# A change to a kernel

A Trainium2 kernel in Tile. Each change is traced through the code before it is run; then its result is given, and at the end why.

## The inputs

From the reference program:

~~~python
D_MODEL = 1024
BATCH = 1
SEQ = 512
DEPTH = 1
N_HEADS_A = 8
N_KV_HEADS_A = 2
HEAD_DIM_A = 64
IDX_HEADS = 8
IDX_DIM = 64
TOPK_MAX = 256
Q_BLOCK = 128
CONV_CH = 512
CONV_WIDTH = 31
N_MEM = 256
MEM_HEADS = 4
MEM_HEAD_DIM = 128
N_BRANCHES = 3
N_GROUPS = 4
EXPERTS_PER_GROUP = 8
N_EXPERTS = N_GROUPS * EXPERTS_PER_GROUP
TOP_K_INNER = 2
D_FF_EXPERT = 256
ROPE_THETA = 10000.0
EPS = 1e-6
SPLIT_SIZES = (
    N_HEADS_A * HEAD_DIM_A,
    N_KV_HEADS_A * HEAD_DIM_A,
    N_KV_HEADS_A * HEAD_DIM_A,
    IDX_HEADS * IDX_DIM,
    IDX_DIM,
    IDX_HEADS,
    2 * CONV_CH,
    MEM_HEADS * MEM_HEAD_DIM,
    N_BRANCHES * D_MODEL,
)
IN_COLS = sum(SPLIT_SIZES)
kernel_name = "hybrid_dsa_conformer_memory_hiermoe"
_drawn_inputs = setup_inputs
def setup_inputs(seed: int = 0) -> dict:
    key = jax.random.key(seed)
    ks = jax.random.split(key, 28)
    f32 = jnp.float32
    L = DEPTH
    def nrm(k, shape, fan_in):
        return jax.random.normal(k, shape, f32) * (fan_in ** -0.5)
    def gain(k, shape):
        return 1.0 + 0.05 * jax.random.normal(k, shape, f32)
    def small(k, shape, s):
        return s * jax.random.normal(k, shape, f32)
    return {
        "x": jax.random.normal(ks[0], (BATCH, SEQ, D_MODEL), f32),
        "mem": jax.random.normal(ks[1], (BATCH, N_MEM, D_MODEL), f32),
        "g_mix": gain(ks[2], (L, D_MODEL)),
        "w_in": nrm(ks[3], (L, D_MODEL, IN_COLS), D_MODEL),
        "b_gate": small(ks[4], (L, N_BRANCHES * D_MODEL), 0.02),
        "g_qa": gain(ks[5], (L, HEAD_DIM_A)),
        "g_ka": gain(ks[6], (L, HEAD_DIM_A)),
        "g_idx_k": gain(ks[7], (L, IDX_DIM)),
        "conv_w": nrm(ks[8], (L, CONV_WIDTH, 1, CONV_CH), CONV_WIDTH),
        "conv_b": small(ks[9], (L, CONV_CH), 0.02),
        "ln_g": gain(ks[10], (L, CONV_CH)),
        "ln_b": small(ks[11], (L, CONV_CH), 0.02),
        "g_mem": gain(ks[12], (L, D_MODEL)),
        "w_mem_kv": nrm(ks[13], (L, D_MODEL, 2 * MEM_HEADS * MEM_HEAD_DIM), D_MODEL),
        "g_qm": gain(ks[14], (L, MEM_HEAD_DIM)),
        "g_km": gain(ks[15], (L, MEM_HEAD_DIM)),
        "w_br_a": nrm(ks[16], (L, N_HEADS_A * HEAD_DIM_A, D_MODEL), N_HEADS_A * HEAD_DIM_A),
        "w_br_b": nrm(ks[17], (L, CONV_CH, D_MODEL), CONV_CH),
        "w_br_m": nrm(ks[18], (L, MEM_HEADS * MEM_HEAD_DIM, D_MODEL), MEM_HEADS * MEM_HEAD_DIM),
        "w_o": nrm(ks[19], (L, D_MODEL, D_MODEL), D_MODEL),
        "g_ffn": gain(ks[20], (L, D_MODEL)),
        "w_rg": nrm(ks[21], (L, D_MODEL, N_GROUPS), D_MODEL),
        "b_rg": small(ks[22], (L, N_GROUPS), 0.01),
        "w_re": nrm(ks[23], (L, D_MODEL, N_EXPERTS), D_MODEL),
        "b_re": small(ks[24], (L, N_EXPERTS), 0.01),
        "w_up": nrm(ks[25], (L, N_EXPERTS, D_MODEL, 2 * D_FF_EXPERT), D_MODEL),
        "w_down": nrm(ks[26], (L, N_EXPERTS, D_FF_EXPERT, D_MODEL), D_FF_EXPERT),
    }
def setup_inputs(seed=0):
    import zlib
    import numpy as np
    out = dict(_drawn_inputs(seed))
    spreads = {}
    factors = {'b_gate': 6.985,
     'g_qa': 3.334,
     'g_ka': 4.107,
     'ln_b': 11.698,
     'g_mem': 3.831,
     'g_qm': 5.763,
     'g_km': 5.743,
     'b_rg': 10.811,
     'b_re': 14.3,
     'conv_b': 6.149,
     'ln_g': 4.329,
     'g_ffn': 3.533}
    for name, (base, spread) in spreads.items():
        noise = np.random.default_rng([zlib.crc32(name.encode()), seed]).standard_normal(out[name].shape)
        drawn = base * np.exp(spread * noise) if base else spread * noise
        out[name] = __import__('jax').numpy.asarray(drawn.astype(out[name].dtype))
    for name, factor in factors.items():
        out[name] = (out[name] * factor).astype(out[name].dtype)
    return out
~~~

## The kernel

This version passes the check below. Parts that the changes do not touch are left out, as marked.

~~~python
from contextlib import ExitStack
import numpy as np
import concourse.bass as bass
import concourse.tile as tile
from concourse import mybir
F32 = mybir.dt.float32
F32R = mybir.dt.float32r
F16 = mybir.dt.float16
BF16 = mybir.dt.bfloat16
I32 = mybir.dt.int32
U32 = mybir.dt.uint32
AF = mybir.ActivationFunctionType
ALU = mybir.AluOpType
AX = mybir.AxisListType
PSUM = bass.MemoryType.PSUM
DRAM = bass.MemoryType.DRAM
P = 128
D = 1024
S = 512
NT = S // P
KD = D // P
NH = 8
HD = 64
CC = 512
CW = 31
NM = 256
MH = 4
NG = 4
EPG = 8
NE = 32
FF = 256
NW = NE // 2
CAP = 64
EPS = 1e-6
BIG = 1.0e30
GONE = -3.0e38
ENGS = (mybir.EngineType.Pool, mybir.EngineType.Activation, mybir.EngineType.PE,
        mybir.EngineType.DVE, mybir.EngineType.SP)
C_OFF = {}
_n = 0
for _name, _w in (("ones", P), ("iota", P), ("iota32", NE), ("pri", NG), ("tok", NT),
                  ("ident", P), ("tri", P), ("diag", P), ("cos", NT * 32), ("sin", NT * 32)):
    C_OFF[_name] = (_n, _n + _w)
    _n += _w
C_KEEP = C_OFF["ident"][0]
C_COLS = _n
S_OFF = {}
_n = 0
for _name, _w in (("g_mix", KD), ("g_mem", KD), ("b_gate", 24), ("conv_b", 4), ("ln_g", 4), ("ln_b", 4),
                  ("g_qm", 1), ("g_km", 1), ("conv_w", 4 * CW), ("g_qa", HD), ("g_k", 3 * HD),
                  ("g_ffn", KD), ("b_r", 36), ("w_r", KD * 36), ("pad", 1)):
    S_OFF[_name] = (_n, _n + _w)
    _n += _w
S_COLS = _n
W_KEYS = ([(n, c) for c in range(4) for n in ("cg", "ca", "qm")] + [(n, k) for n in ("kv", "wo") for k in range(KD)]
          + [("pj", b, c) for b in range(3) for c in range(4)] + [("gt", b, c) for b in range(3) for c in range(8)]
          + [("rkv", i) for i in range(3)] + [(n, i) for n in ("rqi", "rqa") for i in range(4)])
RING = 3
RING_A = 9
RING_B = 6
SPLIT = 3
RINGS = (("w3", RING_B), ("w1", RING_A), ("ot", 4), ("mg", 4), ("w", RING), ("wh", SPLIT), ("wl", SPLIT), ("xc", 2),
         ("hw", 3), ("hx", 2), ("wg", 1), ("s5", 2))
CONV_LOW = 1500
TOPK_LOW = 900
def build(nc, tc, I, O, dbg=None):
    V, A, G, T, SY = nc.vector, nc.scalar, nc.gpsimd, nc.tensor, nc.sync
    es = ExitStack()
    with es:
        cpool = es.enter_context(tc.tile_pool(name="cpool", bufs=1))
        wpool = es.enter_context(tc.tile_pool(name="wpool", bufs=RING))
        spool = es.enter_context(tc.tile_pool(name="spool", bufs=SPLIT))
        mpool = es.enter_context(tc.tile_pool(name="mpool", bufs=1))
        dpool = es.enter_context(tc.tile_pool(name="dpool", bufs=1, space=DRAM))
        h2d = dpool.tile([S, D], F32, name="h2d")
        def mark(label):
            if dbg and hasattr(dbg, "mark"):
                dbg.mark(label)
        xt0 = [mpool.tile([P, D], F32, name=f"x{t}", tag="mg", bufs=4) for t in range(NT)]
        p1a, p1b, pps = ExitStack(), ExitStack(), ExitStack()
        hp = es.enter_context(tc.tile_pool(name="hp", bufs=1, side="right"))
        bp = p1b.enter_context(tc.tile_pool(name="bp", bufs=1, side="right"))
        gp = p1a.enter_context(tc.tile_pool(name="gp", bufs=1))
        cst = cpool.tile([P, C_KEEP], F32, name="cst")
        csg = gp.tile([P, C_COLS - C_KEEP], F32, name="csg")
        sm = gp.tile([P, S_COLS], F32, name="sm")
        A.dma_start(sm[:, 0:2 * KD], I["sm"][:, 0:2 * KD])
        C = {k: cst[:, a:b] if b <= C_KEEP else csg[:, a - C_KEEP:b - C_KEEP] for k, (a, b) in C_OFF.items()}
        Q = {k: sm[:, a:b] for k, (a, b) in S_OFF.items()}
        ident = C["ident"]
        identr = cpool.tile([P, P], F32R, name="identr")
        tri16 = cpool.tile([P, 2 * P], BF16, name="tri16")
        nhalf = cpool.tile([P, 16], F32, name="nhalf")
        G.memset(nhalf, -0.5)
        def small(name, n, dt=F32, tag="small", bufs=16):
            return cpool.tile([P, n], dt, name=name, tag=tag, bufs=bufs)
        def split_into(wh, wl, w):
            A.copy(wh, w)
            V.tensor_sub(wl, w, wh.bitcast(F32))
        def raw_w(*key):
            w = wpool.tile([P, 1024], F32, name="w", tag="w")
            SY.dma_start(w, I["wp"][W_KEYS.index(key)])
            return w
        def split_w(w, n=1024):
            wh = spool.tile([P, 1024], F32R, name="wh", tag="wh")
            wl = spool.tile([P, 1024], F32R, name="wl", tag="wl")
            split_into(wh[:, :n], wl[:, :n], w[:, :n])
            return wh, wl
        def next_w(*key, n=1024):
            return split_w(raw_w(*key), n)
        def rsqrt(out, src, mul, add):
            V.tensor_scalar(out, src, mul, add, op0=ALU.mult, op1=ALU.add)
            G.tensor_tensor(out, out, nhalf[:, :out.shape[1]], op=ALU.pow)
        def evac_split(hi, lo, ps, scale=None):
            if scale is None:
                A.copy(hi, ps)
                V.tensor_sub(lo, ps, hi.bitcast(F32))
            else:
                A.activation(hi, ps, AF.Copy, scale=scale)
                V.scalar_tensor_tensor(lo, ps, scale, hi.bitcast(F32), op0=ALU.mult, op1=ALU.subtract)
        def mm3(ps, ah, al, bh, bl, first, last):
            T.matmul(ps, ah, bh, start=first, stop=False)
            T.matmul(ps, ah, bl, start=False, stop=False)
            T.matmul(ps, al, bh, start=False, stop=last)
        pp = pps.enter_context(tc.tile_pool(name="pp", bufs=1, space=PSUM))
        def mmt(name="mm"):
            return pp.tile([P, 512], F32, name=name, tag="mm", bufs=3)
        def pvt(name="pv"):
            return pp.tile([P, 512], F32, name=name, tag="pv", bufs=1)
        def sct(name="sc"):
            return pp.tile([P, 512], F32, name=name, tag="sc", bufs=2)
        def trt(dt=F32):
            return pp.tile([P, 512], dt, name="tr", tag="tr", bufs=2)
        BUFS = dict(A=8, B=8, gt=8, y=4, pt=5, ph=2, pl=2, ms=4)
        def g2(tag, name, dt=F32, shape=(P, 512)):
            pool = bp if tag in ("A", "B") else gp
            return pool.tile(list(shape), dt, name=name, tag=tag, bufs=BUFS[tag])
        def h_pairs(name):
            hi, lo = [], []
            for k in range(KD):
                if k >= 3:
                    x2 = hp.tile([P, 1024], F32R, name=f"{name}{k}", tag="hw" if k < 6 else "hx", bufs=3 if k < 6 else 2)
                    hi.append(x2[:, 0:512])
                    lo.append(x2[:, 512:1024])
                    continue
                tags = ("xh", "xl") if k < 2 else ("th", "ah")
                hi.append(hp.tile([P, 512], F32R, name=f"{name}h{k}", tag=tags[0], bufs=2 if k < 2 else 1))
                lo.append(hp.tile([P, 512], F32R, name=f"{name}l{k}", tag=tags[1], bufs=2 if k < 2 else 1))
            return hi, lo
        def ot_pair(name):
            return [[hp.tile([P, 2, S], F32R, name=f"{name}{v}{i}", tag="ot", bufs=4) for i in range(2)] for v in "hl"]
        conv_w = gp.tile([P, 4 * CW], F32, name="conv_wh")
        bgate = gp.tile([P, 24], F32, name="bgate")
        lng = gp.tile([P, 8], F32, name="lng")
        gqk = gp.tile([P, 1], F32, name="gqk")
        b_r = cpool.tile([P, 36], F32, name="b_r")
        gwr = cpool.tile([P, KD * 36], F32, name="gwr")
        def rope_tables(g, name):
            t = gp.tile([P, NT, 4, 32], F32, name=name)
            cos = C["cos"].rearrange("p (t d) -> p t d", t=NT)
            sin = C["sin"].rearrange("p (t d) -> p t d", t=NT)
            g1 = g[:, None, 0:32].to_broadcast([P, NT, 32])
            g2_ = g[:, None, 32:64].to_broadcast([P, NT, 32])
            V.tensor_mul(t[:, :, 0, :], cos, g1)
            V.tensor_mul(t[:, :, 1, :], sin, g2_)
            V.tensor_mul(t[:, :, 2, :], cos, g2_)
            V.tensor_mul(t[:, :, 3, :], sin, g1)
            return t
        def sum_sq(ss, xt, on_act, tag="ms"):
            junk = g2(tag, "junk", BF16, (P, D))
            if on_act:
                A.activation(junk, xt, AF.Square, accum_out=ss)
            else:
                V.tensor_tensor_reduce(junk, xt, xt, scale=1.0, scalar=0.0, op0=ALU.mult, op1=ALU.add, accum_out=ss)
        mark("mem kv")
        kv_raw = [raw_w("kv", 0)]
        mx = [hp.tile([P, D], F32, name=f"m{i}", tag=("hx", "hw")[i // 2], bufs=2 + i // 2) for i in range(4)]
# ... lines 178 to 189 left out
        def transpose_x():
            for k in range(KD):
                ps = (trt if k % 2 == 0 else sct)()
                for t in range(NT):
                    T.transpose(ps[:, t * P:(t + 1) * P], xn[2 * t + k // 4][:, (k % 4) * P:(k % 4 + 1) * P], ident)
                evac_split(hh[k], hl[k], ps, Q["g_mix"][:, k:k + 1])
# ... lines 196 to 250 left out
        def cm_unit(ps, wh, wl, rh=None, rl=None):
            rh, rl = rh or hh, rl or hl
            n = len(rh)
            for a, b in ((wh, rh), (wl, rh), (wh, rl)):
                for k in range(n):
                    T.matmul(ps, a[:, k * P:(k + 1) * P], b[k], start=(a is wh and b is rh and k == 0),
                             stop=(b is rl and k == n - 1))
        mark("conv")
        U = [gp.tile([P, CW - 1 + S], F32, name=f"u{c}", tag="u", bufs=4) for c in range(4)]
        Y = [None] * 4
        def conv_tap(c, j):
            w = conv_w[:, c * CW + j:c * CW + j + 1]
            if j == 0:
                Y[c] = g2("y", f"y{c}")
                V.tensor_scalar(Y[c], U[c][:, 0:S], w, Q["conv_b"][:, c:c + 1], op0=ALU.mult, op1=ALU.add)
            else:
                V.scalar_tensor_tensor(Y[c], U[c][:, j:j + S], w, Y[c], op0=ALU.mult, op1=ALU.add)
# ... lines 268 to 286 left out
        V.tensor_copy(tri16[:, P:2 * P], C["ones"])
# ... lines 288 to 294 left out
        QM, PM = {}, {}
# ... lines 296 to 335 left out
        def mem_s2(h):
            pts = PM.pop(h)
            pv = pvt("pvm")
            for b in range(2):
                ps = trt()
                for t in range(NT):
                    o = (t % 2) * 256 + b * P
                    T.transpose(ps[:, t * P:(t + 1) * P], pts[t // 2][:, o:o + P], ident)
                ph, pl = g2("ph", "pmh", F32R), g2("pl", "pml", F32R)
                evac_split(ph, pl, ps)
                mm3(pv, vmh[b][:, h * P:(h + 1) * P], vml[b][:, h * P:(h + 1) * P], ph, pl, b == 0, b == 1)
            evac_split(omh[h // 2][:, h % 2, :], oml[h // 2][:, h % 2, :], pv)
        def gate_unit(b, c):
            ps = mmt("gate")
            cm_unit(ps, *next_w("gt", b, c))
            t = g2("gt", "gt")
            A.activation(t, ps, AF.Tanh, scale=0.5, bias=bgate[:, b * 8 + c:b * 8 + c + 1])
            return t
        MG = [None] * 4
        def merged(c):
            if MG[c // 2] is None:
                MG[c // 2] = mpool.tile([P, 1024], F32, name=f"mg{c // 2}", tag="mg", bufs=4)
            return MG[c // 2][:, (c % 2) * 512:(c % 2 + 1) * 512]
# ... lines 359 to 430 left out
        wix = gp.tile([P, 32], F32, name="wix")
# ... lines 432 to 484 left out
        QI = {}
# ... lines 486 to 491 left out
        def idx_scores(t):
            n = (t + 1) * P
            sc = gp.tile([P, CW - 1 + S], F32, name=f"score{t}", tag="u", bufs=4)[:, 0:n]
# ... lines 495 to 510 left out
        def topk(t):
            with tc.high_priority(offset=-TOPK_LOW):
                for r in range(16):
                    v8 = small(f"v8{t}", 8, tag="v8", bufs=4)
                    V.max(v8, sel[t])
                    V.match_replace(sel[t], v8, sel[t], GONE)
                V.tensor_scalar(sel[t], sel[t], GONE * 0.5, -BIG, op0=ALU.is_gt, op1=ALU.mult)
# ... lines 518 to 523 left out
        rsa = gp.tile([P, 32], F32, name="rsa")
        raws = tm_group(512, 2, range(NT), "rqa")
        QA = {}
# ... lines 527 to 553 left out
        rs = pvt("rs")
# ... lines 555 to 568 left out
        PA = {}
        def a_s1(t, kv):
# ... lines 571 to 576 left out
            for h in range(4):
# ... lines 578 to 582 left out
                V.tensor_tensor_reduce(pt[:, 0:n], s[:, 0:n], mask, scale=1.0, scalar=GONE, op0=ALU.add,
                                       op1=ALU.max, accum_out=m[:, h:h + 1])
                V.scalar_tensor_tensor(m[:, h:h + 1], m[:, h:h + 1], -1.0, rs[:, h:h + 1], op0=ALU.mult, op1=ALU.mult)
                A.activation(pt[:, 0:n], pt[:, 0:n], AF.Exp, scale=rs[:, h:h + 1], bias=m[:, h:h + 1],
                             accum_out=l[:, h:h + 1])
                V.reciprocal(l[:, h:h + 1], l[:, h:h + 1])
                if h < 4:
                    V.tensor_scalar_mul(pt[:, 0:n], pt[:, 0:n], l[:, h:h + 1])
                else:
                    A.activation(pt[:, 0:n], pt[:, 0:n], AF.Copy, scale=l[:, h:h + 1])
                pts.append(pt)
            PA[t, kv] = pts
        def a_s2(t, kv):
            pts = PA.pop((t, kv))
            pv = pvt("pva")
            for b in range(t + 1):
# ... lines 599 to 632 left out
        mark("w_o")
        p1a.close()
        p1b.close()
        ea = es.enter_context(tc.tile_pool(name="ea", bufs=1, reuse_waits="tile"))
        rp = es.enter_context(tc.tile_pool(name="rp", bufs=1, side="right", reuse_waits="tile"))
        def pair(j):
            e = (j // EPG) * 2 * EPG + j % EPG
            return e, e + EPG
        seq = []
        for j in range(NW + 1):
            if j < NW:
                seq += [(e, c) for c in range(4) for e in pair(j)]
            if j >= 1:
                seq += [(e, 4 + f) for f in range(2) for e in pair(j - 1)]
        pools = dict(ot=hp, hw=hp, hx=hp, w3=rp, xc=rp, w1=ea, w=wpool, wh=spool, wl=spool, s5=ea, wg=ea, mg=mpool)
        slots = [tag for tag, n in RINGS for _ in range(n)]
        bufs = {tag: slots.count(tag) for tag in slots}
        fetched, used = [], [0]
        def fetch(count, behind=None):
            for n in range(len(fetched), min(len(fetched) + count, len(seq))):
                tag = slots[n % len(slots)]
                w = pools[tag].tile([P, 1024], F32, name="we", tag=tag, bufs=bufs[tag])
                if behind is not None and tag == "s5":
                    G.tensor_copy(w[:, 0:1], behind[:, 0:1])
                e, c = seq[n]
                SY.dma_start(w, I["we"][e, c])
                fetched.append(w)
        def expert_raw(e, c):
            n = used[0]
            assert seq[n] == (e, c)
            used[0] += 1
            if len(fetched) <= n:
                fetch(n + 1 - len(fetched))
            w, fetched[n] = fetched[n], None
            return w
        def eat(tag, name, bufs=1, dt=F32):
            return ea.tile([P, 1024], dt, name=name, tag=tag, bufs=bufs)
        x_v = I["xt"].rearrange("k p n -> p k n")
        X = []
        for c in range(KD // 2):
            xt = rp.tile([P, 2, S], F32, name=f"xr{c}", tag="xc", bufs=2)
            SY.dma_start(xt, x_v[:, 2 * c:2 * c + 2])
            X.append(xt)
        wo_raw = [raw_w("wo", c) for c in range(KD)]
        gB = eat("wg", "gB")
        A.dma_start(gB, I["gf"].to_broadcast([P, D]))
        out_v = O["out"][0:S, :].rearrange("(t p) d -> p t d", p=P)
        h2d_v = h2d.rearrange("(t p) d -> p t d", p=P)
        fetch(RING_B + RING_A + 4 + 4)
        lg = sct("lg")
        zz = eat("s4a", "zz")
        G.memset(zz[:, 0:148], 0.0)
        T.matmul(lg[:, 0:148], zz[:, 0:P], zz[:, 0:148], start=True, stop=False)
        lists = pvt("lists")
        def back(c, xs):
            ps = trt()
            for t in range(NT):
                T.transpose(ps[:, t * P:(t + 1) * P], xs[:, t * P:(t + 1) * P], ident)
            ys = eat("s5", "x1t", 2)
            if c < KD - 2:
                A.activation(xs[:, 512:1024], ps, AF.Square)
                V.reduce_sum(sqs[:, :, c], xs[:, 512:1024].rearrange("p (t d) -> p t d", t=NT), axis=AX.X)
            A.copy(ys[:, 0:512], ps)
            g = gB[:, None, c * P:(c + 1) * P].to_broadcast([P, NT, P])
            V.tensor_mul(ys[:, 512:1024].rearrange("p (t d) -> p t d", t=NT), ps.rearrange("p (t d) -> p t d", t=NT), g)
            y3 = ys.rearrange("p (s t d) -> p s t d", s=2, t=NT)
            A.dma_start(h2d_v[:, :, c * P:(c + 1) * P], y3[:, 1])
            A.dma_start(out_v[:, :, c * P:(c + 1) * P], y3[:, 0])
        sqs = ea.tile([P, NT, KD], F32, name="sqs")
        XS = [None] * KD
        for c in range(KD + 1):
            if c < KD:
                ps = mmt("wo")
                wh, wl = split_w(wo_raw[c])
                for k in range(KD):
                    mm3(ps, wh[:, k * P:(k + 1) * P], wl[:, k * P:(k + 1) * P], mgh[k], mgl[k], k == 0, k == KD - 1)
                xs = eat(("s4a", "s4b")[c % 2], "x1c", 1 + c % 2)
                V.tensor_add(xs[:, 0:512], ps, X[c // 2][:, c % 2])
                if c >= KD - 2:
# ... lines 712 to 729 left out
        scr, taken = eat("wg", "scratch"), [0]
        def r3(name, *dims, at=None, dt=F32):
            n = int(np.prod(dims))
            if at is None:
                at = taken[0]
                taken[0] += n
            assert at + n <= 1024
            t_ = scr[:, at:at + n]
            if dt is not F32:
                t_ = t_.bitcast(dt)
            ax = " ".join(f"a{i}" for i in range(len(dims)))
            return t_, t_.rearrange(f"p ({ax}) -> p {ax}", **{f"a{i}": d_ for i, d_ in enumerate(dims)})
        rs = small("rsx", NT)
        V.scalar_tensor_tensor(rs, lg[:, 144:144 + NT], 1.0 / D, sq7, op0=ALU.mult, op1=ALU.add)
        G.tensor_tensor(rs, rs, nhalf[:, 0:NT], op=ALU.pow)
        _, L = r3("lgs", NT, 36)
        V.tensor_mul(L, lg[:, 0:144].rearrange("p (t e) -> p t e", t=NT), rs[:, :, None].to_broadcast([P, NT, 36]))
        V.tensor_add(L, L, b_r[:, None, :].to_broadcast([P, NT, 36]))
        with tc.high_priority(offset=-60):
            back(KD - 1, xs)
        gm1 = small("gm1", NT)
        V.reduce_max(gm1, L[:, :, 0:NG], axis=AX.X)
        d4f, d4 = r3("d4", NT, NG)
        V.tensor_sub(d4, L[:, :, 0:NG], gm1[:, :, None].to_broadcast([P, NT, NG]))
        _, pr = r3("pr", NT, NG)
        pm = small("pm", NT)
        V.scalar_tensor_tensor(pr, d4, 0.0, C["pri"][:, None, :].to_broadcast([P, NT, NG]), op0=ALU.is_equal, op1=ALU.mult)
        V.reduce_max(pm, pr, axis=AX.X)
        V.tensor_sub(pr, pr, pm[:, :, None].to_broadcast([P, NT, NG]))
        emf, em = r3("em", NT, NG, EPG)
        V.scalar_tensor_tensor(em, pr[:, :, :, None].to_broadcast([P, NT, NG, EPG]), BIG,
                               L[:, :, NG:36].rearrange("p t (g e) -> p t g e", g=NG), op0=ALU.mult, op1=ALU.add)
        v8f, v8 = r3("tv8", NT, 8)
        i8f, i8 = r3("ti8", NT, 8, dt=U32)
        for t in range(NT):
            V.max(v8[:, t, :], emf[:, t * NE:(t + 1) * NE])
        for t in range(NT):
            V.max_index(i8[:, t, :], v8[:, t, :], emf[:, t * NE:(t + 1) * NE])
        _, oh = r3("oh", NT, 2, NE)
        V.tensor_tensor(oh, C["iota32"][:, None, None, :].to_broadcast([P, NT, 2, NE]),
                        i8[:, :, 0:2, None].to_broadcast([P, NT, 2, NE]), op=ALU.is_equal)
        WS = ea.tile([P, NT * NE], BF16, name="wsum")
        V.tensor_add(WS.rearrange("p (t e) -> p t e", t=NT), oh[:, :, 0, :], oh[:, :, 1, :])
        R = sct("rank")
        T.matmul(R[:, 0:NT * NE], tri16[:, 0:P], WS, start=True, stop=False)
        for u in range(1, NT):
            T.matmul(R[:, u * NE:NT * NE], tri16[:, P:2 * P], WS[:, 0:(NT - u) * NE], start=False, stop=(u == NT - 1))
        V16 = ea.tile([P, 2 * NT, NE], F16, name="slot_tok")
        V.tensor_mul(V16.rearrange("p (t k) e -> p t k e", t=NT), oh,
                     C["tok"][:, :, None, None].to_broadcast([P, NT, 2, NE]))
        SLOT = cpool.tile([P, 2 * NT], F32, name="slot")
        _, rk = r3("rk", NT, 2, NE)
        V.tensor_mul(rk, oh, R[:, 0:NT * NE].rearrange("p (t e) -> p t e", t=NT)[:, :, None, :].to_broadcast([P, NT, 2, NE]))
        V.reduce_sum(SLOT.rearrange("p (t k) -> p t k", t=NT), rk, axis=AX.X)
        mark("lists")
        def one_hot(rt, sl):
            V.tensor_tensor(rt[:, 0:2 * NT * CAP].rearrange("p (i s) -> p i s", s=CAP),
                            C["iota"][:, None, 0:CAP].to_broadcast([P, 2 * NT, CAP]),
                            sl[:, :, None].to_broadcast([P, 2 * NT, CAP]), op=ALU.is_equal)
        def list_mm(ps, rt, val):
            for i in range(2 * NT):
                for h in range(2):
                    T.matmul(ps[h * CAP:(h + 1) * CAP], rt[:, i * CAP:(i + 1) * CAP], val(i, h),
                             start=(i == 0), stop=(i == 2 * NT - 1))
        V16v = V16.rearrange("p n (q h i) -> p n h q i", q=2, h=2)
        def token_lists(ps, rt):
            list_mm(ps[:, 0:NW].rearrange("p (q i) -> p q i", q=2), rt, lambda i, h: V16v[:, i, h])
        def slot_tokens(ps, pool, tag):
            idx = pool.tile([P, NW], I32, name=tag + "idx")
            V.tensor_scalar_add(idx, ps[:, 0:NW], float(S))
            return idx
        def slot_scales(ps, pool, tag):
            hr = pool.tile([P, NW], F32, name=tag + "hr")
            V.tensor_copy(hr, ps[:, 0:NW])
            wt = pool.tile([P, NW], F32, name=tag + "wt")
            V.tensor_mul(wt, ps[:, NW:2 * NW], hr)
            return hr, wt
        RB = eat("s4b", "soh16", 2).bitcast(F16)
        one_hot(RB, SLOT)
        token_lists(lists, RB)
        midx = slot_tokens(lists, cpool, "m")
        e4f, e4 = r3("e4", NT, NG)
        A.activation(e4, d4, AF.Exp)
        dv, ex, se = small("dv", NT), small("ex", NT), small("se", NT)
        V.tensor_sub(dv, v8[:, :, 1], v8[:, :, 0])
        A.activation(ex, dv, AF.Exp)
        V.reduce_sum(se, e4, axis=AX.X)
        _, w2 = r3("w2", NT, 2)
        V.scalar_tensor_tensor(w2[:, :, 0], ex, 1.0, se, op0=ALU.add, op1=ALU.mult)
        V.reciprocal(w2[:, :, 0], w2[:, :, 0])
        V.tensor_mul(w2[:, :, 1], w2[:, :, 0], ex)
        VT = ea.tile([P, 2 * NT, 2, NE], F32, name="slot_val")
        v4 = VT.rearrange("p (t k) a e -> p t k a e", t=NT)
        V.tensor_mul(v4[:, :, :, 0, :], oh, rs[:, :, None, None].to_broadcast([P, NT, 2, NE]))
        V.tensor_mul(v4[:, :, :, 1, :], oh, w2[:, :, :, None].to_broadcast([P, NT, 2, NE]))
        VTv = VT.rearrange("p n a (q h i) -> p n h a q i", q=2, h=2)
        def scale_lists(ps, rt):
            list_mm(ps[:, 0:2 * NW].rearrange("p (a q i) -> p a q i", a=2, q=2), rt, lambda i, h: VTv[:, i, h])
        RT = eat("wg", "soh")
        one_hot(RT, SLOT)
        scales = sct("scales")
        scale_lists(scales, RT)
        mlist = (midx,) + slot_scales(scales, cpool, "m")
        cn = sct("count")
        for t in range(NT):
            T.matmul(cn[:, 0:NE], tri16[:, P:2 * P], WS[:, t * NE:(t + 1) * NE], start=(t == 0), stop=(t == NT - 1))
        mxc = small("mxc", 1)
        V.reduce_max(mxc, cn[:, 0:NE], axis=AX.X)
        mxi = cpool.tile([P, NW + 1], I32, name="mxi")
        V.tensor_copy(mxi[:, 0:1], mxc)
        mxp = small("mxp", NW)
        V.reduce_max(mxp.rearrange("p (q i) -> p q i", q=2), cn[:, 0:NE].rearrange("p (q h i) -> p q i h", q=2, h=2),
                     axis=AX.X)
        V.tensor_copy(mxi[:, 1:], mxp)
        pps.close()
        mark("experts")
        eq = es.enter_context(tc.tile_pool(name="eq", bufs=1, space=PSUM, reuse_waits="tile"))
        def ht(tag, name, dt=F32):
            return hp.tile([P, 512], dt, name=name, tag=tag, bufs=2 if tag in ("xh", "xl") else 1)
        xg = [eat("s4a", "xg0", dt=F32R), eat("xg1", "xg1", dt=F32R)]
        for g in xg:
            G.memset(g.bitcast(F32), 0.0)
        def gather(j, ix):
            G.indirect_dma_start(out=xg[j % len(xg)].bitcast(F32), out_offset=None, in_=h2d,
                                 in_offset=bass.IndirectOffsetOnAxis(ap=ix[:, j:j + 1], axis=0),
                                 bounds_check=S - 1, oob_is_err=False)
        XT = {}
        def window_x(j, hold=None):
            xt = [ht("xh", "xt"), ht("xl", "xt")]
            for i in range(2):
                ps = eq.tile([P, 512], F32R, name="xtr", tag="tr", bufs=2)
                for k in range(4):
                    o = (4 * i + k) * P
                    T.transpose(ps[:, k * P:(k + 1) * P], xg[j % len(xg)][:, o:o + P], identr)
                (A.copy if i else V.tensor_copy)(xt[i], ps.bitcast(F32))
            return xt
        acts = ht("th", "acts")
        acth = ht("ah", "acth")
        def activate(ps, lst, j):
            hr, wt = lst[1][:, j:j + 1], lst[2][:, j:j + 1]
            ac = acts[:, (j % 2) * FF:(j % 2 + 1) * FF]
            A.activation(ac, ps[:, 0:FF], AF.Silu, scale=hr)
            V.scalar_tensor_tensor(ac, ps[:, FF:2 * FF], wt, ac, op0=ALU.mult, op1=ALU.mult)
            return ac
        def scatter(j, yp, ix):
            y = eat("s4b", "y", 2)
            A.copy(y[:, 0:512], yp[0])
            V.tensor_copy(y[:, 512:1024], yp[1])
            G.indirect_dma_start(out=O["out"], out_offset=bass.IndirectOffsetOnAxis(ap=ix[:, j:j + 1], axis=0),
                                 in_=y, in_offset=None, bounds_check=S - 1, oob_is_err=False, compute_op=ALU.add)
        def up(xt, c, ws, ps):
            for i in range(2):
                k = 2 * c + i
                o = (k % 4) * P
                for h in range(2):
                    T.matmul(ps[h * CAP:(h + 1) * CAP], xt[k // 4][:, o + h * CAP:o + (h + 1) * CAP],
                             ws[h][:, i * 512:(i + 1) * 512], start=(k == 0), stop=(k == KD - 1))
        def act_t(ac, j):
            pt = eq.tile([P, FF], F32, name="atr", tag="at", bufs=2)
            for f in range(2):
                T.transpose(pt[:, f * P:(f + 1) * P], ac[:, f * P:(f + 1) * P], ident)
            at = acth[:, (j % 2) * FF:(j % 2 + 1) * FF]
            V.tensor_copy(at, pt)
            return at
        def down(at, f, ws, yp):
            for n in range(2):
                for h in range(2):
                    T.matmul(yp[n][h * CAP:(h + 1) * CAP], at[:, f * P + h * CAP:f * P + (h + 1) * CAP],
                             ws[h][:, n * 512:(n + 1) * 512], start=(f == 0), stop=(f == 1))
        def down_all(j):
            yp = [eq.tile([P, 512], F32, name=f"dn{n}", tag="dn", bufs=2) for n in range(2)]
            for f in range(2):
                down(AT[j], f, [expert_raw(e, 4 + f) for e in pair(j)], yp)
            scatter(j, yp, mlist[0])
        AC, AT = {}, {}
        gather(0, mlist[0])
        gather(1, mlist[0])
        fetch(len(slots) - len(fetched), midx)
        XT[0] = window_x(0)
        gather(2, mlist[0])
        for j in range(NW):
            ps = eq.tile([P, 512], F32, name="up", tag="up", bufs=2)
            for c in range(4):
                if c == 2:
                    if j >= 1:
                        AT[j - 1] = act_t(AC.pop(j - 1), j - 1)
                    if j + 1 < NW:
                        XT[j + 1] = window_x(j + 1)
                    if j + 3 < NW:
                        gather(j + 3, mlist[0])
                up(XT[j], c, [expert_raw(e, c) for e in pair(j)], ps)
            AC[j] = activate(ps, mlist, j)
            if j >= 1:
                down_all(j - 1)
        AT[NW - 1] = act_t(AC.pop(NW - 1), NW - 1)
        down_all(NW - 1)
        mark("overflow")
        def value(i):
            return nc.values_load(mxi[0:1, i:i + 1], min_val=0, max_val=S,
                                  skip_runtime_bounds_check_because="a count of at most 512 tokens")
        def extra_windows(j, sl):
            with tc.For_i(0, S // CAP - 1, 1):
                V.tensor_scalar_add(sl, sl, -float(CAP))
                ps = eq.tile([P, 512], F32, name="lists2", tag="tr", bufs=2)
                rb = eat("wg", "soh16o").bitcast(F16)
                one_hot(rb, sl)
                token_lists(ps, rb)
                idx = slot_tokens(ps, ea, "o")
                ro = eat("wg", "soh2")
                ps = eq.tile([P, 512], F32, name="scales2", tag="tr", bufs=2)
                one_hot(ro, sl)
                scale_lists(ps, ro)
                lst = (idx,) + slot_scales(ps, ea, "o")
                gather(j, lst[0])
                xt = window_x(j)
                ps = eq.tile([P, 512], F32, name="up", tag="up", bufs=2)
                def chunks(c):
                    ws = []
                    for e in pair(j):
                        w = rp.tile([P, 1024], F32, name="w3", tag="w3", bufs=RING_B)
                        SY.dma_start(w, I["we"][e, c])
                        ws.append(w)
                    return ws
                for c in range(4):
                    up(xt, c, chunks(c), ps)
                at = act_t(activate(ps, lst, j), j)
                yp = [eq.tile([P, 512], F32, name=f"dn{n}", tag="dn", bufs=2) for n in range(2)]
                for f in range(2):
                    down(at, f, chunks(4 + f), yp)
                scatter(j, yp, lst[0])
        most = value(0)
        with tc.If(most > CAP):
            for j in range(NW):
                cj = value(1 + j)
                with tc.If(cj > CAP):
                    sl = small("sl", 2 * NT, tag="sl", bufs=1)
                    V.tensor_copy(sl, SLOT)
                    extra_windows(j, sl)
def layout(x, mem, g_mix, w_in, b_gate, g_qa, g_ka, g_idx_k, conv_w, conv_b, ln_g, ln_b, g_mem, w_mem_kv,
           g_qm, g_km, w_br_a, w_br_b, w_br_m, w_o, g_ffn, w_rg, b_rg, w_re, b_re, w_up, w_down):
    f = lambda a: np.ascontiguousarray(np.asarray(a))
    w_in = f(w_in)[0]
    wk = w_in.reshape(KD, P, -1).transpose(1, 0, 2)
    def cm(cols):
        return wk[:, :, cols].reshape(P, 1024)
    ch = {}
    wkv = f(w_mem_kv)[0].reshape(KD, P, 1024)
    wo = f(w_o)[0].reshape(KD, P, 1024).transpose(1, 0, 2)
    for c in range(4):
        ch["cg", c] = cm(slice(1864 + c * P, 1864 + (c + 1) * P))
        ch["ca", c] = cm(slice(1352 + c * P, 1352 + (c + 1) * P))
        ch["qm", c] = cm(slice(2376 + c * P, 2376 + (c + 1) * P))
    for k in range(KD):
        ch["kv", k] = wkv[k]
        ch["wo", k] = wo[:, :, k * P:(k + 1) * P].reshape(P, 1024)
    for b, w in enumerate((w_br_a, w_br_b, w_br_m)):
        w = f(w)[0].reshape(4, P, 4, 2, P).transpose(2, 1, 3, 0, 4)
        for c in range(4):
            ch["pj", b, c] = w[c].reshape(P, 1024)
        for c in range(8):
            ch["gt", b, c] = cm(slice(2888 + b * 1024 + c * P, 2888 + b * 1024 + (c + 1) * P))
    def tm(name, idx, per):
        w = np.concatenate([wk[:, :, a:b] for a, b in idx], axis=2)
        for i, k in enumerate(range(0, KD, per)):
            c = w[:, k:k + per].reshape(P, -1)
            if c.shape[1] < 1024:
                c = np.concatenate([c, np.zeros((P, 1024 - c.shape[1]), np.float32)], axis=1)
            ch[name, i] = c
    tm("rkv", [(512, 640), (1280, 1344), (640, 768), (1344, 1352)], 3)
    tm("rqi", [(768, 1280)], 2)
    tm("rqa", [(0, 512)], 2)
    wp = np.stack([ch[k] for k in W_KEYS])
    up = f(w_up)[0].reshape(NE, 4, 2, P, 512).transpose(0, 1, 3, 2, 4).reshape(NE, 4, P, 1024)
    dn = f(w_down)[0].reshape(NE, 2, P, 1024)
    we = np.ascontiguousarray(np.concatenate([up, dn], axis=1))
    def col(a, n):
        return f(a)[0].reshape(n, P).T
    def row(a):
        a = f(a)[0]
        return np.broadcast_to(a, (P, a.shape[0]))
    cw = f(conv_w)[0][:, 0, :].reshape(CW, 4, P).transpose(2, 1, 0).reshape(P, 4 * CW)
    wr = np.concatenate([f(w_rg)[0], f(w_re)[0]], axis=1).reshape(KD, P, 36).transpose(1, 0, 2).reshape(P, -1)
    parts = dict(g_mix=col(g_mix, KD), g_mem=col(g_mem, KD), b_gate=col(b_gate, 24), conv_b=col(conv_b, 4),
                 ln_g=col(ln_g, 4), ln_b=col(ln_b, 4), g_qm=col(g_qm, 1), g_km=col(g_km, 1), conv_w=cw,
                 g_qa=row(g_qa), g_k=np.concatenate([row(g_ka), row(g_ka), row(g_idx_k)], axis=1),
                 g_ffn=col(g_ffn, KD), b_r=np.concatenate([row(b_rg), row(b_re)], axis=1), w_r=wr, pad=np.zeros((P, 1), np.float32))
    sm = np.ascontiguousarray(np.concatenate([parts[k] for k in S_OFF], axis=1).astype(np.float32))
    x, mem = f(x)[0], f(mem)[0]
    return dict(x=x.reshape(NT, P, D), xt=np.ascontiguousarray(x.T).reshape(KD, P, S), mem=mem.reshape(2, P, D),
                memt=np.ascontiguousarray(mem.T.reshape(2, 4, P, 256).transpose(0, 2, 1, 3)).reshape(2, P, D), wp=wp, we=we, sm=sm,
                gf=f(g_ffn), cst=constants())
def constants():
    p = np.arange(P)
    inv = (10000.0 ** (-np.arange(32) / 32.0)).astype(np.float32)
    ang = (np.arange(S, dtype=np.float32)[:, None] * inv[None, :]).astype(np.float32)
    parts = dict(
        ident=np.eye(P), tri=(p[:, None] < p[None, :]), ones=np.ones((P, P)),
        iota=np.broadcast_to(p[None, :], (P, P)), diag=np.where(p[None, :] <= p[:, None], 0.0, -BIG),
        cos=np.cos(ang.astype(np.float64)).reshape(NT, P, 32).transpose(1, 0, 2).reshape(P, -1),
        sin=np.sin(ang.astype(np.float64)).reshape(NT, P, 32).transpose(1, 0, 2).reshape(P, -1),
        iota32=np.broadcast_to(np.arange(NE)[None, :], (P, NE)),
        pri=np.broadcast_to(np.array([8.0, 4, 2, 1])[None, :], (P, NG)),
        tok=np.arange(NT)[None, :] * P + p[:, None] - S)
    return np.ascontiguousarray(np.concatenate([np.asarray(parts[k], np.float32) for k in C_OFF], axis=1))
def kernel(**inputs):
    import concourse.bacc as bacc
    from concourse.bass_utils import run_bass_kernel_spmd
    arrays = {f"in_{k}": v for k, v in layout(**inputs).items()}
    nc = bacc.Bacc("TRN2", target_bir_lowering=False, num_devices=1)
    I = {k[3:]: nc.dram_tensor(k, v.shape, mybir.dt.from_np(v.dtype), kind="ExternalInput").ap()
         for k, v in arrays.items()}
    O = {"out": nc.dram_tensor("out", (S, D), F32, kind="ExternalOutput").ap()}
    with tile.TileContext(nc) as tc:
        build(nc, tc, I, O)
    r = run_bass_kernel_spmd(nc, [arrays], core_ids=[0])
    return r.results[0]["out"].reshape(1, S, D)
~~~

## The check

Each version is built for the chip and then run in the instruction-level simulator with its race detector on. The run must end, and the outputs must be finite and agree with the reference within bounds. A version can fail by a data race, a semaphore race, a deadlock, NaN or inf, wrong values, a read of memory that it has not written, or a refusal by the build. The simulator fills memory that was never written with NaN and refuses most reads of bytes that still belong to an earlier tile. Tile gives a tile its slot at its first write; tiles of one tag take their slots in the order in which the code first writes them, while other ready work may be reordered; a deadlock over slots is found when the kernel is built.

## Change 1, to the kernel above

~~~diff
--- before.py
+++ after.py
@@ -38,7 +38,7 @@
         mybir.EngineType.DVE, mybir.EngineType.SP)
 C_OFF = {}
 _n = 0
-for _name, _w in (("ones", P), ("iota", P), ("iota32", NE), ("pri", NG), ("tok", NT),
+for _name, _w in (("ones", P), ("iota", P), ("iota32", NE), ("pri", NG), ("tok", NT), ("tie", NE),
                   ("ident", P), ("tri", P), ("diag", P), ("cos", NT * 32), ("sin", NT * 32)):
     C_OFF[_name] = (_n, _n + _w)
     _n += _w
@@ -636,11 +636,21 @@
         ea = es.enter_context(tc.tile_pool(name="ea", bufs=1, reuse_waits="tile"))
         rp = es.enter_context(tc.tile_pool(name="rp", bufs=1, side="right", reuse_waits="tile"))
         def pair(j):
+            if j == NW:
+                return "x0", "x1"
             e = (j // EPG) * 2 * EPG + j % EPG
             return e, e + EPG
+        busy = []
+        def chunk(e, c):
+            if isinstance(e, int):
+                return I["we"][e, c]
+            if not busy:
+                busy.extend(nc.values_load(most2[0:1, h:h + 1], engines=(mybir.EngineType.SP,), min_val=0, max_val=NE - 1,
+                                           skip_runtime_bounds_check_because="an index of 32 values") for h in range(2))
+            return I["we"][bass.ds(busy[int(e[1])], 1), c].rearrange("o p n -> (o p) n")
         seq = []
-        for j in range(NW + 1):
-            if j < NW:
+        for j in range(NW + 2):
+            if j <= NW:
                 seq += [(e, c) for c in range(4) for e in pair(j)]
             if j >= 1:
                 seq += [(e, 4 + f) for f in range(2) for e in pair(j - 1)]
@@ -655,7 +665,7 @@
                 if behind is not None and tag == "s5":
                     G.tensor_copy(w[:, 0:1], behind[:, 0:1])
                 e, c = seq[n]
-                SY.dma_start(w, I["we"][e, c])
+                SY.dma_start(w, chunk(e, c))
                 fetched.append(w)
         def expert_raw(e, c):
             n = used[0]
@@ -794,15 +804,15 @@
         V16v = V16.rearrange("p n (q h i) -> p n h q i", q=2, h=2)
         def token_lists(ps, rt):
             list_mm(ps[:, 0:NW].rearrange("p (q i) -> p q i", q=2), rt, lambda i, h: V16v[:, i, h])
-        def slot_tokens(ps, pool, tag):
-            idx = pool.tile([P, NW], I32, name=tag + "idx")
-            V.tensor_scalar_add(idx, ps[:, 0:NW], float(S))
+        def slot_tokens(ps, pool, tag, n=NW):
+            idx = pool.tile([P, n], I32, name=tag + "idx")
+            V.tensor_scalar_add(idx, ps[:, 0:n], float(S))
             return idx
-        def slot_scales(ps, pool, tag):
-            hr = pool.tile([P, NW], F32, name=tag + "hr")
-            V.tensor_copy(hr, ps[:, 0:NW])
-            wt = pool.tile([P, NW], F32, name=tag + "wt")
-            V.tensor_mul(wt, ps[:, NW:2 * NW], hr)
+        def slot_scales(ps, pool, tag, n=NW):
+            hr = pool.tile([P, n], F32, name=tag + "hr")
+            V.tensor_copy(hr, ps[:, 0:n])
+            wt = pool.tile([P, n], F32, name=tag + "wt")
+            V.tensor_mul(wt, ps[:, n:2 * n], hr)
             return hr, wt
         RB = eat("s4b", "soh16", 2).bitcast(F16)
         one_hot(RB, SLOT)
@@ -833,13 +843,49 @@
         cn = sct("count")
         for t in range(NT):
             T.matmul(cn[:, 0:NE], tri16[:, P:2 * P], WS[:, t * NE:(t + 1) * NE], start=(t == 0), stop=(t == NT - 1))
+        key, k8 = small("key", NE, tag="key", bufs=2), small("k8", 8)
+        V.tensor_add(key, cn[:, 0:NE], C["tie"])
+        V.max(k8, key)
+        most2 = cpool.tile([P, 8], U32, name="most2")
+        V.max_index(most2, k8, key)
+        busyf = small("busyf", 2)
+        V.tensor_copy(busyf, most2[:, 0:2])
+        _, mk = r3("mk", NT, 2, 2, at=0)
+        V.tensor_tensor(mk, i8[:, :, 0:2, None].to_broadcast([P, NT, 2, 2]),
+                        most2[:, None, None, 0:2].to_broadcast([P, NT, 2, 2]), op=ALU.is_equal)
+        m3 = mk.rearrange("p t k h -> p (t k) h")
+        SLOT2 = cpool.tile([P, 2 * NT], F32, name="slot2")
+        off, beyond = small("off", 2 * NT), small("beyond", 2 * NT)
+        V.tensor_add(off, m3[:, :, 0], m3[:, :, 1])
+        V.scalar_tensor_tensor(SLOT2, off, -float(CAP), SLOT, op0=ALU.mult, op1=ALU.add)
+        V.tensor_scalar_add(beyond, SLOT, -float(CAP))
+        X16 = cpool.tile([P, 2 * NT, 2], F16, name="xtok")
+        V.tensor_mul(X16.rearrange("p (t k) h -> p t k h", t=NT), mk,
+                     C["tok"][:, :, None, None].to_broadcast([P, NT, 2, 2]))
+        XV = cpool.tile([P, 2 * NT, 2, 2], F32, name="xval")
+        xv = XV.rearrange("p (t k) h a -> p t k h a", t=NT)
+        V.tensor_mul(xv[:, :, :, :, 0], mk, rs[:, :, None, None].to_broadcast([P, NT, 2, 2]))
+        V.tensor_mul(xv[:, :, :, :, 1], mk, w2[:, :, :, None].to_broadcast([P, NT, 2, 2]))
+        XB = eat("s4b", "soh16x", 2).bitcast(F16)
+        one_hot(XB, beyond)
+        extra = sct("extra")
+        list_mm(extra[:, 0:1], XB, lambda i, h: X16[:, i, h:h + 1])
+        xlist = (slot_tokens(extra, cpool, "x", 1),)
+        XR = eat("s4b", "sohx", 2)
+        one_hot(XR, beyond)
+        extra = sct("extra2")
+        list_mm(extra[:, 0:2], XR, lambda i, h: XV[:, i, h, :])
+        xlist += slot_scales(extra, cpool, "x", 1)
+        left = small("left", NE, tag="key", bufs=2)
+        V.tensor_scalar(left, C["iota32"], busyf[:, 0:1], None, op0=ALU.is_equal)
+        V.scalar_tensor_tensor(left, C["iota32"], busyf[:, 1:2], left, op0=ALU.is_equal, op1=ALU.add)
+        V.scalar_tensor_tensor(left, left, -float(CAP), cn[:, 0:NE], op0=ALU.mult, op1=ALU.add)
         mxc = small("mxc", 1)
-        V.reduce_max(mxc, cn[:, 0:NE], axis=AX.X)
+        V.reduce_max(mxc, left, axis=AX.X)
         mxi = cpool.tile([P, NW + 1], I32, name="mxi")
         V.tensor_copy(mxi[:, 0:1], mxc)
         mxp = small("mxp", NW)
-        V.reduce_max(mxp.rearrange("p (q i) -> p q i", q=2), cn[:, 0:NE].rearrange("p (q h i) -> p q i h", q=2, h=2),
-                     axis=AX.X)
+        V.reduce_max(mxp.rearrange("p (q i) -> p q i", q=2), left.rearrange("p (q h i) -> p q i h", q=2, h=2), axis=AX.X)
         V.tensor_copy(mxi[:, 1:], mxp)
         pps.close()
         mark("experts")
@@ -849,9 +895,10 @@
         xg = [eat("s4a", "xg0", dt=F32R), eat("xg1", "xg1", dt=F32R)]
         for g in xg:
             G.memset(g.bitcast(F32), 0.0)
-        def gather(j, ix):
+        def gather(j, ix, col=None):
+            col = j if col is None else col
             G.indirect_dma_start(out=xg[j % len(xg)].bitcast(F32), out_offset=None, in_=h2d,
-                                 in_offset=bass.IndirectOffsetOnAxis(ap=ix[:, j:j + 1], axis=0),
+                                 in_offset=bass.IndirectOffsetOnAxis(ap=ix[:, col:col + 1], axis=0),
                                  bounds_check=S - 1, oob_is_err=False)
         XT = {}
         def window_x(j, hold=None):
@@ -865,17 +912,19 @@
             return xt
         acts = ht("th", "acts")
         acth = ht("ah", "acth")
-        def activate(ps, lst, j):
-            hr, wt = lst[1][:, j:j + 1], lst[2][:, j:j + 1]
+        def activate(ps, lst, j, col=None):
+            col = j if col is None else col
+            hr, wt = lst[1][:, col:col + 1], lst[2][:, col:col + 1]
             ac = acts[:, (j % 2) * FF:(j % 2 + 1) * FF]
             A.activation(ac, ps[:, 0:FF], AF.Silu, scale=hr)
             V.scalar_tensor_tensor(ac, ps[:, FF:2 * FF], wt, ac, op0=ALU.mult, op1=ALU.mult)
             return ac
-        def scatter(j, yp, ix):
+        def scatter(j, yp, ix, col=None):
+            col = j if col is None else col
             y = eat("s4b", "y", 2)
             A.copy(y[:, 0:512], yp[0])
             V.tensor_copy(y[:, 512:1024], yp[1])
-            G.indirect_dma_start(out=O["out"], out_offset=bass.IndirectOffsetOnAxis(ap=ix[:, j:j + 1], axis=0),
+            G.indirect_dma_start(out=O["out"], out_offset=bass.IndirectOffsetOnAxis(ap=ix[:, col:col + 1], axis=0),
                                  in_=y, in_offset=None, bounds_check=S - 1, oob_is_err=False, compute_op=ALU.add)
         def up(xt, c, ws, ps):
             for i in range(2):
@@ -896,33 +945,40 @@
                 for h in range(2):
                     T.matmul(yp[n][h * CAP:(h + 1) * CAP], at[:, f * P + h * CAP:f * P + (h + 1) * CAP],
                              ws[h][:, n * 512:(n + 1) * 512], start=(f == 0), stop=(f == 1))
+        def lists_of(j):
+            return (mlist, j) if j < NW else (xlist, 0)
+        def fill(j):
+            if j <= NW:
+                lst, col = lists_of(j)
+                gather(j, lst[0], col)
         def down_all(j):
             yp = [eq.tile([P, 512], F32, name=f"dn{n}", tag="dn", bufs=2) for n in range(2)]
             for f in range(2):
                 down(AT[j], f, [expert_raw(e, 4 + f) for e in pair(j)], yp)
-            scatter(j, yp, mlist[0])
+            lst, col = lists_of(j)
+            scatter(j, yp, lst[0], col)
         AC, AT = {}, {}
-        gather(0, mlist[0])
-        gather(1, mlist[0])
+        fill(0)
+        fill(1)
         fetch(len(slots) - len(fetched), midx)
         XT[0] = window_x(0)
-        gather(2, mlist[0])
-        for j in range(NW):
+        fill(2)
+        for j in range(NW + 1):
             ps = eq.tile([P, 512], F32, name="up", tag="up", bufs=2)
             for c in range(4):
                 if c == 2:
                     if j >= 1:
                         AT[j - 1] = act_t(AC.pop(j - 1), j - 1)
-                    if j + 1 < NW:
+                    if j + 1 <= NW:
                         XT[j + 1] = window_x(j + 1)
-                    if j + 3 < NW:
-                        gather(j + 3, mlist[0])
+                    fill(j + 3)
                 up(XT[j], c, [expert_raw(e, c) for e in pair(j)], ps)
-            AC[j] = activate(ps, mlist, j)
+            lst, col = lists_of(j)
+            AC[j] = activate(ps, lst, j, col)
             if j >= 1:
                 down_all(j - 1)
-        AT[NW - 1] = act_t(AC.pop(NW - 1), NW - 1)
-        down_all(NW - 1)
+        AT[NW] = act_t(AC.pop(NW), NW)
+        down_all(NW)
         mark("overflow")
         def value(i):
             return nc.values_load(mxi[0:1, i:i + 1], min_val=0, max_val=S,
@@ -963,7 +1019,7 @@
                 cj = value(1 + j)
                 with tc.If(cj > CAP):
                     sl = small("sl", 2 * NT, tag="sl", bufs=1)
-                    V.tensor_copy(sl, SLOT)
+                    V.tensor_copy(sl, SLOT2)
                     extra_windows(j, sl)
 def layout(x, mem, g_mix, w_in, b_gate, g_qa, g_ka, g_idx_k, conv_w, conv_b, ln_g, ln_b, g_mem, w_mem_kv,
            g_qm, g_km, w_br_a, w_br_b, w_br_m, w_o, g_ffn, w_rg, b_rg, w_re, b_re, w_up, w_down):
@@ -1029,7 +1085,8 @@
         sin=np.sin(ang.astype(np.float64)).reshape(NT, P, 32).transpose(1, 0, 2).reshape(P, -1),
         iota32=np.broadcast_to(np.arange(NE)[None, :], (P, NE)),
         pri=np.broadcast_to(np.array([8.0, 4, 2, 1])[None, :], (P, NG)),
-        tok=np.arange(NT)[None, :] * P + p[:, None] - S)
+        tok=np.arange(NT)[None, :] * P + p[:, None] - S,
+        tie=np.broadcast_to((NE - 1 - np.arange(NE))[None, :] / 64.0, (P, NE)))
     return np.ascontiguousarray(np.concatenate([np.asarray(parts[k], np.float32) for k in C_OFF], axis=1))
 def kernel(**inputs):
     import concourse.bacc as bacc
~~~

### Trace

1. Diff in order.
   - `C_OFF` gains `tie` (32 columns, before `ident`), so `C_KEEP` grows by 32 floats in `cst`.
   - `pair(16)` gives `"x0","x1"`. `chunk` loads two SP registers from `most2`. `seq` gets a 17th pair, and `fetch` uses `chunk`.
   - `slot_tokens` and `slot_scales` take a width `n`.
   - After `cn`: new `key`/`left` (tag `key`, 2 slots), `k8`, `busyf`, `off`, `beyond` (tag `small`), `most2`, `SLOT2`, `X16`, `XV`. `mk` is a view in `scr` (tag `wg`). `XB` and `XR` are in `s4b`, and two more PSUM tiles go in tag `sc`. `mxc` and `mxp` now come from `left`.
   - `gather`, `activate` and `scatter` take `col`. `lists_of` and `fill` are new. The main loop runs 17 windows, and overflow starts from `SLOT2`.
   - `constants` adds `tie`.

2. Constants. The parts are concatenated by the keys of `C_OFF`, and `tie` is present in both. Its values (31-e)/64 stay below 0.5, so integer counts keep their order and all 32 keys differ. `V.max_index` therefore returns two different experts. `C["tie"]` ends before `C_KEEP`, so it lies in `cst`, from `cpool`, which stays open.

3. Sequence. Before: 16·8 + 16·4 = 192 chunks; after: 17·8 + 17·4 = 204. First trip j=0: eight up chunks. Middle j=8: eight up chunks, then four down chunks of pair 7. Last in the loop, j=16: eight of the x pair, then four of pair 15. Then `down_all(16)` takes `("x0",4),("x1",4),("x0",5),("x1",5)`, which is what j=17 of `seq` lists. The assert in `expert_raw` holds. The early fetches cover 23 and then 42 chunks (sum of `RINGS`: 6+9+4+4+3+3+3+2+3+2+1+2), all with integer experts, so `chunk` does not name `most2` before it exists.

4. Gather rotation. `fill(0)` and `fill(1)` fill xg[0] and xg[1]; `window_x(0)` reads xg[0], then `fill(2)`. At j=13, `window_x(14)` reads xg[0] and `fill(16)` writes it; at j=15, `window_x(16)` reads it. At j=14 and above `fill` does nothing. Column 0 of `xlist` is right for width 1. These line up.

5. Scratch columns: `lgs` 144, `d4` 16, `pr` 16, `em` 128, `tv8` 32, `ti8` 32, `oh` 256, `rk` 256, `e4` 16, `w2` 8, making 904 of 1024. `mk` with `at=0` takes columns 0 to 15, over `lgs`, whose readers come earlier in the code. The range is legal, and V writes it before its readers.

6. Whose slot is that range in? `scr, taken = eat("wg", "scratch"), [0]` with `bufs=1`. Later, above the hunk, `RT = eat("wg", "soh")` followed by `one_hot(RT, SLOT)` asks for the same single slot. In the old order the last printed uses of `scr` (`oh`, `w2` into `VT`) precede `RT`, so `scr` could be released before `RT` was written.

7. After the change, what still touches `scr` below `RT`? `V.tensor_tensor(mk, i8[:, :, 0:2, None]...` writes `mk` and reads `i8`. `off`, `X16` and `xv` read `mk`, and the last `xv` line reads `w2`. All of these are accesses of the `scratch` tile. A release depends on all accessors, so `RT` cannot take the slot until these run. Could Tile simply hoist them ahead of `one_hot(RT, SLOT)`? Other ready work may be reordered, so the question is what they need.

8. Their needs: `mk` compares against `most2`, which comes from `key`. `V.add(key)` is spelled `V.tensor_add(key, cn[:, 0:NE], C["tie"])`, so `cn` must be written. `cn` is `sct("count")`, tag `sc`, 2 slots. The printed order of that tag near here is `rank`, `scales`, `count`, `extra`, `extra2`. Tiles of one tag get their slots at first write, in code order, so `count` is first written after `scales`.

9. First write of `scales`: `scale_lists(scales, RT)`, a matmul whose stationary operand is `rt[:, i * CAP:(i + 1) * CAP]` of `RT`. So it waits for `one_hot(RT, SLOT)`. The chain closes: `RT` needs `scratch` released; that needs the `mk` write; that needs `most2`; that needs `count`; that needs `scales` first; that needs `RT`. No instruction in this ring can become ready, whatever the engine queues do. The two `sc` slots are no help, since it is the order of first writes that holds `count` back.

10. Could a second `wg` slot open? Expert chunks use that tag with `bufs[tag]` = 1 as well, and `gB`, the earlier holder, was a third tile of the same slot. One slot only.

11. A similar question on `sc` alone: `extra2` may take the slot of `count`, while `V.scalar_tensor_tensor(left, left, -float(CAP), cn[:, 0:NE], ...)` reads `cn` later in the code. `left` needs only `iota32`, `busyf` and `cn`, with its own slot in tag `key`, so it can be scheduled ahead of the blocked matmuls. That is not a cycle.

12. `small` ring: from `rsx`, printed allocations run gm1, pm, dv, ex, se, k8, busyf, off, beyond, mxc, mxp. That is under 16, so the late read of `rs` in `xv` does not meet a reuse.

13. Scatter. `pair` for j below 16 joins experts 8 apart, hence in different groups, so one token cannot appear twice in one window. The two busiest experts may share a group, and the top two of a token lie in one group. A token ranked 64 to 127 in both would put its row in the accumulating DMA twice. The Trainium skill's page on DMA says that with a repeated index only one addend lands. Whether such a token exists depends on the data. This is a possible fault, met only if the kernel is built.

14. Weighing: the ring of steps 6 to 9 holds on every schedule and is found when the slots are assigned. The duplicate rows are conditional and later. The left-out lines (parts of `back`, lines 712 to 729) come before `scr` is allocated and do not alter the ring. Forecast: deadlock over the `wg` and `sc` slots, found at build.

Verdict before the run: it deadlocks (chance of passing: 4 in 100).

### Result

The version deadlocked.

~~~text
DeadlockException: Deadlock detected!
Tile we_5151 (needed by I-5152, InstDMACopy from kernel.py::668) is waiting for a slot of tag 'w3' of pool 'rp' (bufs=6); all of that tag's slots are held by we_4276, we_4278, we_4280, we_4282, we_4284, we_4286.
Tile we_5203 (needed by I-5204, InstDMACopy from kernel.py::668) is waiting for a slot of tag 'w1' of pool 'ea' (bufs=9); all of that tag's slots are held by we_4288, we_4290, we_4292, we_4294, we_4296, we_4298, we_4300, we_4302, we_4304.
Tile we_5248 (needed by I-5249, InstDMACopy from kernel.py::668) is waiting for a slot of tag 'ot' of pool 'hp' (bufs=4); all of that tag's slots are held by we_4306, we_4308, we_4310, we_4312.
Tile we_5285 (needed by I-5286, InstDMACopy from kernel.py::668) is waiting for a slot of tag 'mg' of pool 'mpool' (bufs=4); all of that tag's slots are held by we_4314, we_4316, we_4318, we_4320.
Tile we_5305 (needed by I-5306, InstDMACopy from kernel.py::668) is waiting for a slot of tag 'w' of pool 'wpool' (bufs=3); all of that tag's slots are held by we_4703, we_4705, we_4707.
Tile soh_4803 (needed by I-4804, InstTensorTensor from kernel.py::796) is waiting for a slot of tag 'wg' of pool 'ea' (bufs=1); all of that tag's slots are held by scratch_4725.
Tile we_5326 (needed by I-5327, InstDMACopy from kernel.py::668) is waiting for a slot of tag 'wh' of pool 'spool' (bufs=3); all of that tag's slots are held by we_4709, we_4711, we_4713.
Tile we_5336 (needed by I-5337, InstDMACopy from kernel.py::668) is waiting for a slot of tag 'wl' of pool 'spool' (bufs=3); all of that tag's slots are held by we_4715, we_4717, we_4719.
Tile we_5371 (needed by I-5372, InstDMACopy from kernel.py::668) is waiting for a slot of tag 'xc' of pool 'rp' (bufs=2); all of that tag's slots are held by we_4721, we_4723.
Tile we_5383 (needed by I-5384, InstDMACopy from kernel.py::668) is waiting for a slot of tag 'hw' of pool 'hp' (bufs=3); all of that tag's slots are held by we_4922, we_4924, we_4926.
[cut]
~~~

## Trying a fix

Step 9 closes the ring: `soh_4803` is `RT`, waiting for tag 'wg' (bufs=1), held by `scratch_4725`, which the added `mk` and `xv` lines still use. The repair moves the `RT` and `scales` block below them, so `count` precedes `scales`. The printed 'we' waits likely follow; the message is cut.

~~~diff
--- before.py
+++ after.py
@@ -836,9 +836,4 @@
         def scale_lists(ps, rt):
             list_mm(ps[:, 0:2 * NW].rearrange("p (a q i) -> p a q i", a=2, q=2), rt, lambda i, h: VTv[:, i, h])
-        RT = eat("wg", "soh")
-        one_hot(RT, SLOT)
-        scales = sct("scales")
-        scale_lists(scales, RT)
-        mlist = (midx,) + slot_scales(scales, cpool, "m")
         cn = sct("count")
         for t in range(NT):
@@ -867,4 +862,9 @@
         V.tensor_mul(xv[:, :, :, :, 0], mk, rs[:, :, None, None].to_broadcast([P, NT, 2, 2]))
         V.tensor_mul(xv[:, :, :, :, 1], mk, w2[:, :, :, None].to_broadcast([P, NT, 2, 2]))
+        RT = eat("wg", "soh")
+        one_hot(RT, SLOT)
+        scales = sct("scales")
+        scale_lists(scales, RT)
+        mlist = (midx,) + slot_scales(scales, cpool, "m")
         XB = eat("s4b", "soh16x", 2).bitcast(F16)
         one_hot(XB, beyond)
~~~

Every printed use of `scratch` now precedes `RT`, and `count` no longer waits for `scales`. In tag `sc`, `extra` needs `count` or `scales` released, and `left` can read `count` without `extra`; `extra2` needs only the `mlist` reads of `scales`. No tile or byte is added. Remaining risks are the register-indexed chunk loads and the duplicate rows of step 13, which matter only if one token overflows both busiest experts. Passing is more likely than not. Chance of passing: 70 in 100.

The patched version passed the check.

The run confirms that the reordered lines build and agree with the reference in the simulator; the patched version was not run on a chip. The patch cures the cycle; `scales` now waits for the count chain, because `RT` takes its slot only after the `mk` and `xv` lines. "needs only the `mlist` reads" is false: `extra2` also follows `extra` in first writes and reads `XR`.

## Why change 1 failed

Two rules decide the case: tiles of one tag are first written in code order, as the check states, and a release waits for every accessor, as the trace's step 7 uses. The change puts late accesses of `scr` behind `count`. Before it, the last printed uses of `scr`, `oh` and `w2` going into `VT`, came ahead of `RT` and needed nothing from `scales`.

On a chip. The build stops while the instructions are being ordered, so no program exists and nothing reaches a chip.

The trace in hindsight. The forecast was right: steps 6 to 9 decided it, and the message confirms the slot that they name.

Step 14 wrongly counts parts of `back` among the left-out lines. `back` is printed whole, and lines 712 to 729 begin inside the `w_o` loop after it; they still come before `scr`. Recounted, 204 chunks, 42 ring slots and 904 of 1024 scratch columns hold.

Step 3 names fetch totals of 23 and 42. The message shows 11 tiles of `w`, `wh`, `wl` and `xc` held under ids below that of the scratch tile, so a further fetch likely sits in the left-out lines. The conclusion about `most2` stands, because the first 42 chunks belong to integer experts.

Step 13's possible duplicate rows remain in the patched version, which leaves `scatter` unchanged. Its pass on these inputs does not rule out a repeated index on others.

To carry over. When a change adds a late reader or writer of a tile, find the later tile of its tag that needs the slot, which is the next one where the tag has one slot. Check whether the late access depends, through data or through first-write order, on something that this later tile must produce.
